# A change to a kernel

A Trainium2 kernel in Tile. Each change is traced through the code before it is run; then its result is given, and at the end why.

## The inputs

From the reference program:

~~~python
D_MODEL = 2048
BATCH = 1
SEQ = 256
DEPTH = 1
HEAD_DIM = 64
ATTN_HEADS = D_MODEL // 128
KV_HEADS = ATTN_HEADS // 4
Q_DIM = ATTN_HEADS * HEAD_DIM
KV_DIM = KV_HEADS * HEAD_DIM
WINDOW = 128
ATTN_BLOCK = 128
ROPE_THETA = 10000.0
D_INNER = D_MODEL
SSM_HEAD_DIM = 64
SSM_HEADS = D_INNER // SSM_HEAD_DIM
SSM_GROUPS = 4
D_STATE = 128
CONV_WIDTH = 4
CHUNK = 128
CONV_DIM = D_INNER + 2 * SSM_GROUPS * D_STATE
FFN_HIDDEN = -(-(8 * D_MODEL) // (3 * 256)) * 256
PLE_DIM = 256
IN_DIM = Q_DIM + 2 * KV_DIM + D_INNER + CONV_DIM + SSM_HEADS + 2 * D_MODEL
NORM_EPS = 1e-6
SSM_NORM_EPS = 1e-5
ATTN_WIDTH = D_MODEL // 2
N_Q_HEADS = ATTN_WIDTH // HEAD_DIM
N_KV_HEADS = N_Q_HEADS // 4
GQA_GROUP = N_Q_HEADS // N_KV_HEADS
N_BRANCH = 3
CMP_LEN = 32
CMP_STRIDE = 16
CMP_OVERLAP = CMP_LEN // CMP_STRIDE
SLC_LEN = 64
SLC_TOPK = 16
WINDOW_2 = 512
Q_BLOCK = 64
CONV_CHANNELS = D_MODEL - ATTN_WIDTH
CONV_TAPS = 31
D_MIX = ATTN_WIDTH + CONV_CHANNELS
FFN_CONV_TAPS = 3
def setup_inputs(seed=0):
    out = dict(first_inputs(seed))
    for name, value in second_inputs(seed + 1).items():
        if name != "x":
            out[name + "_2"] = value
    return out
def setup_inputs(seed=0):
    import zlib
    import numpy as np
    out = dict(_drawn_inputs(seed))
    spreads = {}
    factors = {'conv_b': 3.386,
     'd_skip': 3.203,
     'sinks': 7.612,
     'g_ple': 6.527,
     'mix_norm_g_2': 5.321,
     'cmp_pos_2': 2.846,
     'conv_b_2': 20.484,
     'conv_ln_g_2': 18.064,
     'conv_ln_b_2': 37.871,
     'ffn_norm_g_2': 3.89,
     'ffn_conv_b_2': 22.066,
     'final_norm_g_2': 22.075}
    for name, (base, spread) in spreads.items():
        noise = np.random.default_rng([zlib.crc32(name.encode()), seed]).standard_normal(out[name].shape)
        drawn = base * np.exp(spread * noise) if base else spread * noise
        out[name] = __import__('jax').numpy.asarray(drawn.astype(out[name].dtype))
    for name, factor in factors.items():
        out[name] = (out[name] * factor).astype(out[name].dtype)
    return out
~~~

## The kernel

This version passes the check below. Parts that the changes do not touch are left out, as marked.

~~~python
import math
from contextlib import ExitStack
import numpy as np
import concourse.bass as bass
import concourse.tile as tile
from concourse import mybir
F32 = mybir.dt.float32
F32R = mybir.dt.float32r
I32 = mybir.dt.int32
AF = mybir.ActivationFunctionType
OP = mybir.AluOpType
AX = mybir.AxisListType
D = 2048
T = 256
# ... lines 15 to 29 left out
def constants():
# ... lines 31 to 40 left out
    half = 32
    c[:, C_FQ:C_FQ + half] = (np.float32(10000.0) **
                              (-np.arange(half, dtype=np.float32) * np.float32(2.0) / np.float32(64)))[None]
# ... lines 44 to 46 left out
    nf = np.maximum(n, 1).astype(np.float32)
    large = 16 + (np.log(nf / np.float32(16)) / np.float32(math.log(8.0)) * np.float32(16)).astype(np.int32)
# ... lines 49 to 53 left out
class Kernel:
    def __init__(self, ctx, tc, I, out, dbg=None):
        self.tc, self.nc, self.I, self.out, self.dbg = tc, tc.nc, I, out, dbg or {}
        pool = lambda name, bufs, **k: ctx.enter_context(tc.tile_pool(name=name, bufs=bufs, **k))
        self.cp = pool("const", 1)
        self.wp = pool("weights", 3)
        self.up = pool("units", 1)
        self.tp = pool("temps", 1)
# ... lines 62 to 71 stand in the diff
    def half(self, store, j, tag="u"):
        if j // 2 not in store:
            store[j // 2] = self.u([128, 2, T], tag=tag)
        return store[j // 2][:, j % 2]
    def t(self, tag, shape=(128, T), dt=F32):
        size, bufs = self.TEMPS[tag]
        shape = list(shape)
        assert 4 * math.prod(shape[1:]) <= size
        return self.tp.tile(shape, dt, name="t_" + tag, tag="t_" + tag, bufs=bufs)
    def p(self, tag="o"):
        return self.ps.tile([128, 512], F32, name="p_" + tag, tag="p_" + tag, bufs=self.BANKS[tag])
    def after(self, made, ref):
        self.tc.add_manual_dep(made.ins, ref.ins.name,
                               mybir.DependencyInfo(mybir.DependencyClass.NoSync, mybir.DependencyReason.DATA))
        return made
    def const(self, name, shape, dt=F32):
        return self.cp.tile(list(shape), dt, name=name)
    def load_split(self, src, kc, nf, pairs=False):
        nc = self.nc
        with self.tc.high_priority(offset=self.wprio):
# ... lines 92 to 103 left out
            if pairs:
                for k in range(kc):
                    a = v[0][:, k].rearrange("p (e i d) -> p e i d", e=2, i=4)
                    h, l = (x[:, k].rearrange("p (i e d) -> p e i d", e=2, i=4) for x in v[1:])
                    nc.scalar.activation(h, a, AF.Copy)
                    nc.vector.tensor_tensor(l, a, h.bitcast(F32), op=OP.subtract)
            else:
                nc.scalar.activation(v[1], v[0], AF.Copy)
                nc.vector.tensor_tensor(v[2], v[0], v[1].bitcast(F32), op=OP.subtract)
        return v[1], v[2]
    def rows(self, w, k0, kc, c0, n):
        return w[k0 * 128:(k0 + kc) * 128, c0:c0 + n].rearrange("(k p) n -> p k n", p=128)
    def lin(self, w, c0, nt, ops, evac, k0=0):
        nc = self.nc
        K = len(ops)
        for g in range(0, nt, 2):
            n = min(2, nt - g)
            o = [self.p() for _ in range(n)]
            for kc in range(0, K, 4):
                m = min(4, K - kc)
                wh, wl = self.load_split(self.rows(w, k0 + kc, m, c0 + g * 128, n * 128), m, n * 128)
                for j in range(n):
                    for k in range(m):
# ... lines 127 to 134 stand in the diff
    def lin_nat(self, srcs, nf, ops, evac):
        nc = self.nc
        K = len(ops)
        o = [self.p() for _ in range(2)]
        step = max(1, min(4, 1024 // nf))
        for kc in range(0, K, step):
            wh, wl = self.load_split(srcs(kc, step), step, nf)
            for t in range(2):
                for k in range(step):
                    x = ops[kc + k]
                    xh, xl = x[:, t * 128:t * 128 + 128], x[:, T + t * 128:T + t * 128 + 128]
# ... lines 146 to 153 stand in the diff
            s = self.t("ht")
            if scale is None:
                nc.scalar.activation(s, o[:, T:], AF.Copy)
                nc.vector.tensor_tensor(s, o[:, :T], s, op=OP.add)
            else:
                nc.scalar.activation(s, o[:, T:], AF.Copy, scale=scale)
                nc.vector.scalar_tensor_tensor(s, o[:, :T], scale, s, op0=OP.mult, op1=OP.add)
        return s
    def scaled(self, o, R, scale=None, out=None):
        s = self.half_sum(o, scale)
        out = s if out is None else out
        self.last = self.nc.gpsimd.tensor_tensor(out, s, R, op=OP.mult)
        return out
    def split(self, op, src, g=None):
        nc = self.nc
        if g is None:
            nc.scalar.activation(op[:, :T], src, AF.Copy)
            nc.vector.tensor_tensor(op[:, T:], src, op[:, :T].bitcast(F32), op=OP.subtract)
        else:
            nc.scalar.activation(op[:, :T], src, AF.Identity, scale=g)
# ... lines 174 to 186 left out
        nc.gpsimd.tensor_tensor(acc, acc, q, op=OP.add)
# ... lines 188 to 197 left out
        for _ in range(2):
# ... lines 199 to 203 left out
    def rstd(self, ssq, n, eps, pre=None):
# ... lines 205 to 213 left out
    def norm(self, acc, n, eps, pre=None):
        with self.tc.high_priority(offset=self.eprio):
            ssq = self.t("n", (128, 2))
            self.sum_tokens(acc, ssq)
            return self.rstd(ssq, n, eps, pre)
    def bcast(self, v, scale=1.0):
        nc = self.nc
        with self.tc.high_priority(offset=self.eprio):
            p = self.p()
            for t in range(2):
                nc.tensor.matmul(p[:, t * 128:t * 128 + 128], v[:, t:t + 1].to_broadcast([128, 128]), self.ident,
                                 start=True, stop=True)
            r = self.t("R")
            nc.scalar.activation(r, p[:, :T], AF.Copy, scale=scale)
        return r
    def setup(self):
        nc, I = self.nc, self.I
        x = I["x"][0]
        self.ident = self.const("ident", (128, 128))
# ... lines 233 to 237 left out
        self.freq, self.bd = c(C_FQ, 32), c(C_BD, 8)
        self.cm = c(C_CM, 32).rearrange("p (t n) -> p t n", t=2)
        self.at, self.V = {}, {}
# ... lines 241 to 246 left out
        self.ones = self.const("ones", (128, 2))
        nc.vector.memset(self.ones, 1.0)
        self.hT = [self.const(f"h{k}", (128, T)) for k in range(KT)]
        self.acc = [self.const(f"acc{i}", (128, T)) for i in range(2)]
    def vectors(self, b):
        nc = self.nc
        v = self.t("q5", (128, 128))
        n = 0
        for name, r, m in VECS[b]:
# ... lines 256 to 260 left out
            else:
                src = src[0].rearrange("j (r p) -> (j r) p", p=128)
            nc.gpsimd.dma_start(v[n:n + m], src[r:r + m])
# ... lines 264 to 270 stand in the diff
    def g(self, name, i):
        b, n = self.at[name, i]
        return self.V[b][:, n:n + 1]
    def first_norm(self):
        nc = self.nc
        ops = []
        for k in range(KT):
            p = self.p()
            for t in range(2):
# ... lines 280 to 286 stand in the diff
                nc.scalar.activation(self.xn[t][c], self.xn[t][c], AF.Square, accum_out=ss[:, t, c:c + 1])
        ssq = self.t("n", (128, 2))
        nc.vector.tensor_reduce(ssq, ss, axis=AX.X, op=OP.add)
        self.rn = self.const("rn", (128, 2))
        nc.vector.tensor_copy(self.rn, self.rstd(ssq, D, 1e-6))
        self.R = self.bcast(self.rn)
        return ops
    def silu_half(self, x, out):
        nc = self.nc
        t = self.t("f1")
        nc.scalar.activation(t, x, AF.Tanh)
        nc.vector.scalar_tensor_tensor(out, t, 1.0, x, op0=OP.add, op1=OP.mult)
    def dt_part(self, ops):
        nc, I = self.nc, self.I
        w = I["w_in"][0]
        b = self.const("hb", (128, 3, 32))
        for i, n in enumerate(("dt_bias", "a_log", "d_skip")):
            nc.gpsimd.dma_start(b[:, i], bass.AP(tensor=I[n].tensor, offset=I[n].offset, ap=[[0, 128], [1, 32]]))
        x = self.t("d", (128, 2, 32))
        def evac(t, o):
            nc.vector.scalar_tensor_tensor(x[:, t], o, self.rn[:, t:t + 1], b[:, 0], op0=OP.mult, op1=OP.add)
        self.lin_nat(lambda k, m: self.rows(w, k, m, DT0, 32), 32, ops, evac)
        dt = self.const("dt", (128, 2, 32))
        f = lambda n: self.t("d", (128, 2, 32))
        ax, q, s, s2, pl = f("d1"), f("d2"), f("d3"), f("d4"), f("d5")
        nc.vector.scalar_tensor_tensor(ax, x, -1.0, x, op0=OP.mult, op1=OP.max)
        nc.scalar.activation(q, ax, AF.Exp, scale=-1.0)
        nc.vector.tensor_scalar(s, q, 2.0, None, op0=OP.add)
        nc.vector.reciprocal(s, s)
        nc.vector.tensor_tensor(s, s, q, op=OP.mult)
        nc.vector.tensor_tensor(s2, s, s, op=OP.mult)
        nc.vector.tensor_scalar(pl, s2, 2.0 / 17, None, op0=OP.mult)
        for c in (15, 13, 11, 9, 7, 5, 3):
            nc.vector.scalar_tensor_tensor(pl, pl, 2.0 / c, s2, op0=OP.add, op1=OP.mult)
        nc.vector.scalar_tensor_tensor(pl, pl, 2.0, s, op0=OP.add, op1=OP.mult)
        nc.vector.scalar_tensor_tensor(dt, x, 0.0, pl, op0=OP.max, op1=OP.add)
        an = f("d6")
        nc.scalar.activation(an[:, 0], b[:, 1], AF.Exp)
        a = self.const("a", (128, 2, 32))
        nc.vector.scalar_tensor_tensor(a, dt, -1.0, an[:, 0:1].to_broadcast([128, 2, 32]), op0=OP.mult, op1=OP.mult)
        self.dt, self.a = dt, a
        self.dsk = self.const("dsk", (128, 16))
        v = b[:, 2].rearrange("p (j e) -> p j e", e=2)
        for e in range(2):
            nc.vector.tensor_copy(self.dsk[e * 64:e * 64 + 64], v[e * 64:e * 64 + 64, :, e])
        p = self.p("S")
        nc.tensor.matmul(p[:, :32], self.strict, a[:, 0], start=True, stop=True)
        self.ds = self.const("ds", (128, 32))
        nc.scalar.activation(self.ds, p[:, :32], AF.Exp)
    def xbc_part(self, ops):
        nc = self.nc
        w = self.I["w_in"][0]
        self.xsT = [None] * 16
        self.xd = [[None] * 4 for _ in range(2)]
        self.BC = [None] * 8
        store = {}
        def evac(j, o):
            xp = self.t("xp", (128, T + 4))
            nc.gpsimd.memset(xp[:, :4], 0.0)
            self.scaled(o, self.R, out=xp[:, 4:])
            acc = self.t("cv")
            cw = lambda i: self.g("conv_w", i * 24 + j)
            nc.scalar.activation(acc, xp[:, 4:], AF.Identity, scale=cw(3), bias=self.g("conv_b", j))
            for i in (2, 1, 0):
                nc.vector.scalar_tensor_tensor(acc, xp[:, i + 1:i + 1 + T], cw(i), acc, op0=OP.mult, op1=OP.add)
            y = self.half(store, j, "C" if j >= 16 else "u")
            self.silu_half(acc, y)
            if j >= 16:
                self.BC[j - 16] = y
                return
            self.xsT[j] = y
# ... lines 358 to 372 stand in the diff
        self.yT = [None] * 16
        for g in range(4):
            BT, CT = self.BC[g], self.BC[4 + g]
            p = self.p("S")
            for c in range(2):
                s = slice(c * 128, c * 128 + 128)
                nc.tensor.matmul(p[:, s], BT[:, s], CT[:, s], start=True, stop=True)
            nc.tensor.transpose(p[:, 256:384], BT[:, :128], self.ident)
            cb = self.t("cb", (128, 2, 128))
            nc.vector.tensor_tensor(cb, p[:, :256].rearrange("s (c l) -> s c l", c=2),
                                    self.tri[:, None, :].to_broadcast([128, 2, 128]), op=OP.mult)
            bn = self.t("q5", (128, 128))
            nc.scalar.activation(bn, p[:, 256:384], AF.Copy)
            xd2 = self.t("sb", (128, 8, 64))
            nc.gpsimd.tensor_tensor(xd2, self.xd[0][g], self.ds[:, 8 * g:8 * g + 8, None].to_broadcast([128, 8, 64]),
                                    op=OP.mult)
            p = self.p("V")
            nc.tensor.matmul(p, bn, xd2.rearrange("s h p -> s (h p)"), start=True, stop=True)
            st = self.t("sb", (128, 512))
            nc.scalar.activation(st, p, AF.Copy)
            for q in range(2):
                hq = g * 8 + q * 4
                M = [None, None]
                for c in range(2):
                    ta = self.t("ta", (128, 4, 128))
# ... lines 398 to 426 left out
    def rope_tables(self):
        nc, I = self.nc, self.I
# ... lines 429 to 433 left out
        ang, ni, nf, r = f("r1"), f("r2", I32), f("r3"), f("r4")
# ... lines 435 to 449 left out
        nc.scalar.activation(h, r, AF.Sin, scale=0.5)
        nc.vector.tensor_tensor(h, h, h, op=OP.mult)
        nc.vector.tensor_scalar(self.cos, h, -2.0, 1.0, op0=OP.mult, op1=OP.add)
    def rope(self, dst, src, t, heads):
# ... lines 454 to 458 left out
        for out, p, q, op in ((lo, a, b, OP.subtract), (hi, b, a, OP.add)):
            x = self.t("f1", (128, 8, 32))[:, :heads]
            y = self.t("f1", (128, 8, 32))[:, :heads]
# ... lines 462 to 466 left out
    def qkv_part(self, ops):
# ... lines 468 to 470 left out
        self.kT = [self.half(ks, i, "B") for i in range(2)]
        self.qT = [self.half(qs, i, "C") for i in range(8)]
        self.vn = [self.const(f"vn{t}", (128, 256)) for t in range(2)]
        def evac_q(half):
            def evac(t, o):
                s = self.u([128, 8, 64], tag="B")
# ... lines 477 to 486 stand in the diff
            nc.scalar.activation(s[:, :4].rearrange("t h d -> t (h d)"), o[:, :256], AF.Identity, scale=self.rn[:, t:t + 1])
# ... lines 488 to 497 stand in the diff
    def loc(self, h):
        return (h // 8) * 4 + h % 4, (h // 4) % 2, h // 8
    def attention(self):
        nc, I = self.nc, self.I
        sk = self.const("sk", (128, 2, 16))
        nc.gpsimd.dma_start(sk[:, 0], bass.AP(tensor=I["sinks"].tensor, offset=I["sinks"].offset, ap=[[0, 128], [1, 16]]))
        nc.vector.tensor_scalar(sk[:, 1], sk[:, 0], -1.0, None, op0=OP.mult)
        self.aop = []
        for kv in range(4):
            an = self.t("sb", (128, 2, 4, 64))
            for t, h0, hs in ((0, kv * 4, 4), (1, kv * 4, 2), (1, kv * 4 + 2, 2)):
                n = 128 + 128 * t
                p = self.p("S")
                for i in range(hs):
                    qt, e, kt = self.loc(h0 + i)
                    pe = slice(e * 64, e * 64 + 64)
                    nc.tensor.matmul(p[:, i * n:i * n + n], self.qT[qt][pe, t * 128:t * 128 + 128], self.kT[kt][pe, :n],
                                     start=True, stop=True)
                s = self.t("ta", (128, hs, n))
                nc.vector.tensor_tensor(s, p.rearrange("q (h k) -> q h k", h=hs),
                                        self.am[:, None, 256 - n:].to_broadcast([128, hs, n]), op=OP.add)
                sm = self.t("sm", (128, 4, 4))
                m, tot = sm[:, 0, :hs], sm[:, 2, :hs]
                nc.vector.tensor_reduce(m, s, axis=AX.X, op=OP.max, negate=True)
                nc.vector.tensor_tensor(m, m, sk[:, 1, h0:h0 + hs], op=OP.min)
                nc.vector.tensor_tensor(sm[:, 1, :hs], m, sk[:, 0, h0:h0 + hs], op=OP.add)
                nc.scalar.activation(sm[:, 1, :hs], sm[:, 1, :hs], AF.Exp)
                for i in range(hs):
                    nc.scalar.activation(s[:, i], s[:, i], AF.Exp, bias=m[:, i:i + 1], accum_out=tot[:, i:i + 1])
                nc.vector.tensor_tensor(tot, tot, sm[:, 1, :hs], op=OP.add)
# ... lines 528 to 538 left out
                d = an[:, t, h0 - kv * 4:h0 - kv * 4 + hs]
                nc.vector.tensor_tensor(d, p[:, :hs * 64].rearrange("q (h d) -> q h d", h=hs),
                                        tot[:, :, None].to_broadcast([128, hs, 64]), op=OP.mult)
            for i in range(2):
                self.aop.append(self.attn_op(an[:, :, 2 * i:2 * i + 2]))
    def attn_op(self, an):
        nc = self.nc
        p = self.p("T")
        for t in range(2):
            nc.tensor.transpose(p[:, t * 128:t * 128 + 128], an[:, t].rearrange("q h d -> q (h d)"), self.ident)
        op = self.new_op("C")
        nc.scalar.activation(op[:, :T], p[:, :T], AF.Copy)
        nc.vector.tensor_tensor(op[:, T:], p[:, :T], op[:, :T].bitcast(F32), op=OP.subtract)
        return op
    def z_part(self, ops):
        nc = self.nc
        def evac(j, o):
            z = self.scaled(o, self.R, 0.5)
            y = self.yT[j]
            self.silu_half(z, z)
# ... lines 559 to 565 stand in the diff
        sg, mop, ta, sgs, tas = {}, {}, {}, {}, {}
        def tanh_gate(j, o, dst, store, tag):
            z = self.scaled(o, self.R, 0.5)
            dst[j] = self.half(store, j, tag)
            nc.scalar.activation(dst[j], z, AF.Tanh)
        def evac_oa(j, o):
            s = self.half_sum(o, 0.5)
            nc.vector.scalar_tensor_tensor(ta[j], ta[j], 1.0, s, op0=OP.add, op1=OP.mult)
        for j in range(0, 16, 2):
            self.lin(w, GA0 + j * 128, 2, ops, lambda i, o: tanh_gate(j + i, o, ta, tas, "A"))
# ... lines 576 to 578 left out
        def evac_os(j, o):
            z = self.scaled(o, self.Rs)
            nc.vector.scalar_tensor_tensor(z, sg[j], 1.0, z, op0=OP.add, op1=OP.mult)
            nc.gpsimd.tensor_tensor(z, z, ta[j], op=OP.add)
# ... lines 583 to 585 left out
    def residual(self, o, j):
        nc = self.nc
        s = self.half_sum(o)
        with self.tc.high_priority(offset=self.eprio):
            nc.vector.tensor_tensor(self.hT[j], self.hT[j], s, op=OP.add)
    def out_part(self, w, ops, gname, last=True, k0=0):
        nxt = [None] * 16
        def evac(j, o):
            self.residual(o, j)
            if last:
                self.add_square(self.acc[0], self.hT[j], j == 0)
# ... lines 597 to 615 stand in the diff
                c = (half * HALF + j) * 128
                self.lin(I["w_gate"][0], c, 2, ops, lambda i, o: evac_gate(j + i, o))
                self.lin(I["w_up"][0], c, 2, ops, lambda i, o: evac_up(j + i, o))
            nxt = self.out_part(I["w_down"][0], act, gname, last=half == 1, k0=half * HALF)
# ... lines 620 to 638 stand in the diff
            s = self.half_sum(o, 0.5)
            h = self.hT[j]
            nc.vector.scalar_tensor_tensor(s, ta[j], 1.0, s, op0=OP.add, op1=OP.mult)
            nc.vector.tensor_tensor(h, h, s, op=OP.add)
            self.add_square(self.acc[0], h, j == 0)
            nc.scalar.activation(h, h, AF.Identity, scale=self.g("g_final", j))
            xop[j] = self.split(self.new_op("C" if j < 4 else "u"), h, self.g("mix_norm_g_2", j))
            self.add_square(self.acc[1], h, j == 0)
# ... lines 647 to 658 stand in the diff
            self.nc.gpsimd.tensor_tensor(self.hT[j], self.hT[j], self.R1, op=OP.mult)
    def conv_part(self, ops):
# ... lines 661 to 663 left out
        def evac_a(j, o):
            a_[j] = self.scaled(o, self.R, 0.5, out=self.t("f1"))
        def evac_g(j, o):
            z = self.scaled(o, self.R, 0.5)
            self.mark = nc.scalar.activation(z, z, AF.Tanh)
            x = self.u([128, 288])
            self.after(nc.gpsimd.memset(x[:, :32], 0.0), self.mark)
# ... lines 671 to 675 left out
    def conv_taps(self):
        nc = self.nc
        self.cv = [None] * 8
# ... lines 679 to 698 left out
    def conv_norm(self):
# ... lines 700 to 706 left out
        R = self.bcast(self.norm(self.acc[1], 1024, 1e-6))
# ... lines 708 to 716 left out
        nc, I = self.nc, self.I
# ... lines 718 to 732 left out
    def load_bias(self, half):
        d = self.toeplitz
        for i in range(half * 4, half * 4 + 4):
            self.bias[i] = self.u([128, 2, 256], tag="A")
            self.nc.gpsimd.dma_start(self.bias[i], bass.AP(tensor=d.tensor, offset=d.offset + i * 2 * 384,
                                                           ap=[[1, 128], [384, 2], [1, 256]]))
    def kv_part(self, ops):
        nc, I = self.nc, self.I
        w = I["w_in_2"][0]
        pos = self.const("pos", (128, 2, 32))
        pn = self.t("q5", (64, 64))
        self.after(nc.gpsimd.dma_start(pn, I["cmp_pos_2"][0].rearrange("a l d -> (a l) d")), self.mark)
        p = self.p("S")
        for e in range(2):
            nc.tensor.transpose(p[:64, e * 64:e * 64 + 64], pn, self.ident[:64, :64])
        nc.vector.tensor_copy(pos[:64].rearrange("d a l -> d (a l)"), p[:64, :64])
        nc.gpsimd.dma_start(pos[64:], pos[:64])
        kvT = [[self.u([128, 2, T]) for _ in range(2)] for _ in range(2)]
        def evac_c(a):
            def evac(j, o):
                x = self.scaled(o, self.R)
                self.mark = self.last
                for b in range(2):
                    nc.gpsimd.tensor_tensor(kvT[a][b][:, j].rearrange("p (m i) -> p m i", i=16),
# ... lines 757 to 764 stand in the diff
        def evac_k(dst):
            def evac(j, o):
                self.scaled(o, self.R, out=dst[j])
            return evac
        self.lin(w, KS0, 2, ops, evac_k(self.ksT))
        self.lin(w, KW0, 2, ops, evac_k(self.kwT))
        self.vsw = [self.u([128, 512]) for _ in range(2)]
        def evac_v(t, o):
            nc.scalar.activation(self.vsw[t], o, AF.Identity, scale=self.rn[:, t:t + 1])
        self.lin_nat(lambda k, m: [self.rows(w, k, m, VS0, 256), self.rows(w, k, m, VW0, 256)], 512, ops, evac_v)
        self.gt = self.const("gt", (128, 2, 48))
        def evac_g(t, o):
            z = self.t("d", (128, 48))
            nc.vector.tensor_scalar(z, o, self.rn[:, t:t + 1], 0.5, op0=OP.mult, op1=OP.mult)
# ... lines 779 to 829 stand in the diff
        qs = {}
        self.qT = [self.half(qs, i, "A") for i in range(8)]
        self.aop = []
        for half in range(2):
            o = [self.p() for _ in range(4)]
            for kc in range(0, KT, 2):
                wh, wl = self.load_split(self.rows(w, kc, 2, half * 512, 512), 2, 512, pairs=True)
                for j in range(4):
                    for k in range(2):
                        s = slice(j * 128, j * 128 + 128)
                        self.mm2(o[j], wh[:, k, s], wl[:, k, s], ops[kc + k], kc + k == 0, kc + k == KT - 1)
            for j in range(4):
# ... lines 842 to 855 stand in the diff
        s = self.t("q5", (128, 8, 16))
        self.after(nc.gpsimd.memset(s, 0.0), self.mark)
        ps = [self.p("S")[:, :128].rearrange("q (h n) -> q h n", h=8) for _ in range(2)]
        for i in range(8):
            qt, e, kt = self.loc(half * 8 + i)
            pe = slice(e * 64, e * 64 + 64)
            nc.tensor.matmul(ps[e][:, i, :n], self.qT[qt][pe, t * 128:t * 128 + 128], self.kc[pe, kt, :n], start=True, stop=True)
        for i in range(0, 8, 2):
            b = self.bias[(half * 8 + i) // 2]
            nc.vector.tensor_tensor(s[:, i:i + 2, :n], ps[i // 4][:, i:i + 2, :n], b[:, :, c0::-16], op=OP.add)
        sm = self.t("sm", (128, 2, 8))
        m, r = sm[:, 0], sm[:, 1]
        v = s[:, :, :n]
        bc = lambda x: x[:, :, None].to_broadcast([128, 8, n])
        nc.vector.tensor_reduce(m, v, axis=AX.X, op=OP.max, negate=True)
        nc.vector.tensor_tensor(v, v, bc(m), op=OP.add)
        nc.scalar.activation(v, v, AF.Exp)
        nc.vector.tensor_reduce(r, v, axis=AX.X, op=OP.add)
        nc.vector.reciprocal(r, r)
        nc.vector.tensor_tensor(r, r, self.gt[:, t, half * 24:half * 24 + 24:3], op=OP.mult)
        nc.vector.tensor_tensor(v, v, self.cm[:, t, None, :n].to_broadcast([128, 8, n]), op=OP.mult)
        nc.vector.tensor_tensor(v, v, bc(r), op=OP.mult)
        p = self.p("T")
        nc.tensor.transpose(p[:, :128], s.rearrange("q h n -> q (h n)"), self.ident)
        pt = self.t("q5", (128, 128))
# ... lines 881 to 890 stand in the diff
        sm = self.t("sm", (128, 2, 4, 2))
        pv = self.p("V")
        pv4 = pv.rearrange("q (h b d) -> q h b d", h=4, b=2)
        for a in range(0, 4, hs):
            p = self.p("S")
            p4 = p.rearrange("q (h b k) -> q h b k", h=hs, b=2)
            s = self.t("ta", (128, hs, 2, n))
            for i in range(hs):
                h = kv * 4 + a + i
                qt, e, kt = self.loc(h)
                pe = slice(e * 64, e * 64 + 64)
                q = self.qT[qt][pe, t * 128:t * 128 + 128]
                for b, k in enumerate((self.ksT, self.kwT)):
                    nc.tensor.matmul(p4[:, i, b], q, k[kt][pe, :n], start=True, stop=True)
            h = kv * 4 + a
            if t:
                bias = self.bias[h // 2][:, h % 2, ::-1]
                nc.vector.tensor_tensor(s[:, 0], p4[:, 0], bias[:, None].to_broadcast([128, 2, n]), op=OP.add)
# ... lines 909 to 912 left out
            m = sm[:, 0, a:a + hs].rearrange("q h b -> q (h b)")
            r = sm[:, 1, a:a + hs].rearrange("q h b -> q (h b)")
            nc.vector.tensor_reduce(m, s3, axis=AX.X, op=OP.max, negate=True)
            for i in range(2 * hs):
# ... lines 917 to 919 left out
            for i in range(4):
                nc.tensor.transpose(p[:, i * 128:i * 128 + 128], s2[:, i * 128:i * 128 + 128], self.ident)
            nc.scalar.activation(s2, p, AF.Copy)
            c = n // 128
            for i in range(4):
                u, k = divmod(i, c)
                b = u % 2
                nc.tensor.matmul(pv4[:, a + u // 2, b], s2[:, i * 128:i * 128 + 128],
                                 self.vsw[k][:, b * 256 + kv * 64:b * 256 + kv * 64 + 64], start=k == 0, stop=k == c - 1)
        r = sm[:, 1]
        nc.vector.reciprocal(r, r)
        g = self.gt[:, t, kv * 12:kv * 12 + 12].rearrange("q (h b) -> q h b", b=3)
# ... lines 932 to 948 stand in the diff
                nc.vector.scalar_tensor_tensor(c, x[:, 2:2 + T], cw(0), c, op0=OP.mult, op1=OP.add)
                return c
            def evac_gate(j, o):
                av[j] = self.t("f1")
                conv(HT + half * HALF + j, o, av[j])
                nc.scalar.activation(av[j], av[j], AF.Silu)
            def evac_a(j, o):
                c = conv(half * HALF + j, o, self.t("cv"))
                nc.gpsimd.tensor_tensor(c, c, av[j], op=OP.mult)
                act[j] = self.split(self.act_op(j), c)
            for j in range(0, HALF, 2):
                c = (half * HALF + j) * 128
                self.lin(I["w_up_2"][0], HID + c, 2, ops, lambda i, o: evac_gate(j + i, o))
                self.lin(I["w_up_2"][0], c, 2, ops, lambda i, o: evac_a(j + i, o))
            if half == 0:
                self.out_part(I["w_down_2"][0], act, None, last=False)
        return act
    def finish(self, act):
        nc, I = self.nc, self.I
        yn = [[self.u([128, 512]) for _ in range(4)] for _ in range(2)]
        def evac(j, o):
            self.residual(o, j)
            h = self.hT[j]
            self.add_square(self.acc[0], h, j == 0)
            v = self.t("f1")
            nc.scalar.activation(v, h, AF.Identity, scale=self.g("final_norm_g_2", j))
            for t in range(2):
                p = self.p("ST"[t])
# ... lines 977 to 982 stand in the diff
                y = yn[t][c]
                if t == 0:
                    nc.scalar.activation(y, y, AF.Identity, scale=r[:, t:t + 1])
# ... lines 986 to 988 left out
    def run(self):
        I = self.I
# ... lines 991 to 999 stand in the diff
        self.vectors(2)
        self.z_part(ops)
# ... lines 1002 to 1005 left out
            self.vectors(b)
        ops = self.ple(nxt)
# ... lines 1008 to 1014 stand in the diff
        with self.tc.high_priority(offset=self.eprio):
            cop = self.conv_norm()
# ... lines 1017 to 1020 left out
_INS = ["x", "p", "positions", "g_mix", "w_in", "conv_w", "conv_b", "dt_bias", "a_log", "d_skip", "g_ssd", "sinks",
        "w_attn_br", "w_ssd_br", "w_o", "g_ffn", "w_gate", "w_up", "w_down", "g_ple", "w_ple_gate", "w_ple_proj",
        "g_final", "rel_bias_2", "mix_norm_g_2", "w_in_2", "cmp_pos_2", "cmp_w1_2", "cmp_w2_2", "conv_w_2",
        "conv_b_2", "conv_ln_g_2", "conv_ln_b_2", "w_out_2", "ffn_norm_g_2", "w_up_2", "ffn_conv_w_2",
        "ffn_conv_b_2", "w_down_2", "final_norm_g_2"]
def program(nc, I, out, dbg=None):
# ... lines 1027 to 1032 left out
    arrays, I = {}, {}
# ... lines 1034 to 1038 left out
        I[n] = nc.dram_tensor(f"in_{n}", a.shape, mybir.dt.from_np(a.dtype), kind="ExternalInput").ap()
# ... lines 1040 to 1043 left out
~~~

## The check

Each version is built for the chip and then run in the instruction-level simulator with its race detector on. The run must end, and the outputs must be finite and agree with the reference within bounds. A version can fail by a data race, a semaphore race, a deadlock, NaN or inf, wrong values, a read of memory that it has not written, or a refusal by the build. The simulator fills memory that was never written with NaN and refuses most reads of bytes that still belong to an earlier tile. Tile gives a tile its slot at its first write; tiles of one tag take their slots in the order in which the code first writes them, while other ready work may be reordered; a deadlock over slots is found when the kernel is built.

## Change 1, to the kernel above

~~~diff
--- before.py
+++ after.py
@@ -62,10 +62,11 @@
         self.ps = pool("psum", 1, space=bass.MemoryType.PSUM)
         self.dp = pool("scratch", 1, space=bass.MemoryType.DRAM)
         self.wprio = 6000
+        self.pending = []
         self.eprio = 2000
     UNITS = {"u": 28, "A": 8, "B": 4, "C": 8}
-    TEMPS = {"ht": (1024, 6), "f1": (1024, 6), "cv": (1024, 2), "xp": (1056, 3), "R": (1024, 3), "ta": (2048, 4),
-             "sb": (2048, 3), "cb": (1024, 1), "q5": (512, 6), "d": (256, 12), "n": (32, 16), "sm": (64, 6)}
+    TEMPS = {"ht": (1024, 5), "f1": (1024, 6), "cv": (1024, 2), "xp": (1056, 3), "R": (1024, 3), "ta": (2048, 4),
+             "sb": (2048, 4), "cb": (1024, 1), "q5": (512, 6), "d": (256, 12), "n": (32, 16), "sm": (64, 6)}
     BANKS = {"o": 4, "S": 2, "T": 1, "V": 1}
     def u(self, shape, dt=F32, tag="u"):
         return self.up.tile(shape, dt, name="unit" + tag, tag="u" + tag, bufs=self.UNITS[tag])
@@ -127,8 +128,9 @@
                         x = ops[kc + k]
                         s = slice(j * 128, j * 128 + 128)
                         self.mm2(o[j], wh[:, k, s], wl[:, k, s], x, kc + k == 0, kc + k == K - 1)
+            self.flush()
             for j in range(n):
-                evac(g + j, o[j])
+                self.later(evac(g + j, o[j]))
     def mm2(self, o, wh, wl, x, first, last):
         self.nc.tensor.matmul(o, wh, x, start=first, stop=False)
         self.nc.tensor.matmul(o[:, T:], wl, x[:, :T], start=False, stop=last)
@@ -146,8 +148,16 @@
                     nc.tensor.matmul(o[t][:, :nf], xh, wh[:, k], start=kc + k == 0, stop=False)
                     nc.tensor.matmul(o[t][:, :nf], xl, wh[:, k], start=False, stop=False)
                     nc.tensor.matmul(o[t][:, :nf], xh, wl[:, k], start=False, stop=kc + k == K - 1)
+        self.flush()
         for t in range(2):
-            evac(t, o[t][:, :nf])
+            self.later(evac(t, o[t][:, :nf]))
+    def later(self, f):
+        if f is not None:
+            self.pending.append(f)
+    def flush(self):
+        todo, self.pending = self.pending, []
+        for f in todo:
+            f()
     def half_sum(self, o, scale=None):
         nc = self.nc
         with self.tc.high_priority(offset=self.eprio):
@@ -264,7 +274,7 @@
             for i in range(m):
                 self.at[name, r + i] = b, n + i
             n += m
-        p = self.p()
+        p = self.p("S")
         nc.tensor.transpose(p[:, :n], v[:n], self.ident[:n, :n])
         self.V[b] = self.const(f"V{b}", (128, n))
         nc.vector.tensor_scalar(self.V[b], p[:, :n], 0.5 if b in HALVED else 1.0, None, op0=OP.mult)
@@ -280,7 +290,7 @@
                 nc.tensor.transpose(p[:, t * 128:t * 128 + 128],
                                     self.xn[t][k // 4][:, (k % 4) * 128:(k % 4) * 128 + 128], self.ident)
             ops.append(self.split(self.new_op(), p[:, :T], self.g("g_mix", k)))
-            nc.scalar.activation(self.hT[k], p[:, :T], AF.Copy)
+            nc.vector.tensor_copy(self.hT[k], p[:, :T])
         ss = self.t("n", (128, 2, 4))
         for t in range(2):
             for c in range(4):
@@ -358,15 +368,18 @@
             if j % 4 == 0:
                 for c in range(2):
                     self.xd[c][j // 4] = self.u([128, 8, 64], tag="A")
-            p = self.p()
-            for c in range(2):
-                nc.tensor.transpose(p[:, c * 128:c * 128 + 128], y[:, c * 128:c * 128 + 128], self.ident)
-            hs = 2 * (j % 4)
-            for c in range(2):
-                d = self.xd[c][j // 4][:, hs:hs + 2]
-                nc.vector.tensor_tensor(d, p[:, c * 128:c * 128 + 128].rearrange("s (h p) -> s h p", h=2),
-                                        self.dt[:, c, 2 * j:2 * j + 2, None].to_broadcast([128, 2, 64]), op=OP.mult)
+            def natural():
+                p = self.p()
+                for c in range(2):
+                    nc.tensor.transpose(p[:, c * 128:c * 128 + 128], y[:, c * 128:c * 128 + 128], self.ident)
+                hs = 2 * (j % 4)
+                for c in range(2):
+                    d = self.xd[c][j // 4][:, hs:hs + 2]
+                    nc.vector.tensor_tensor(d, p[:, c * 128:c * 128 + 128].rearrange("s (h p) -> s h p", h=2),
+                                            self.dt[:, c, 2 * j:2 * j + 2, None].to_broadcast([128, 2, 64]), op=OP.mult)
+            return natural
         self.lin(w, X0 + 2048, 8, ops, lambda j, o: evac(16 + j, o))
+        self.dt_part(ops)
         self.lin(w, X0, 16, ops, evac)
     def ssd(self):
         nc = self.nc
@@ -477,10 +490,14 @@
                 nc.scalar.activation(s.rearrange("t h d -> t (h d)"), o, AF.Identity, scale=self.rn[:, t:t + 1])
                 r = self.u([128, 8, 64], tag="B")
                 self.rope(r.rearrange("t (i e) d -> t e i d", e=2), s, t, 8)
-                for i in range(4):
+                def transposes():
                     p = self.p()
-                    nc.tensor.transpose(p[:, :128], r[:, 2 * i:2 * i + 2], self.ident)
-                    nc.scalar.activation(self.qT[half * 4 + i][:, t * 128:t * 128 + 128], p[:, :128], AF.Copy, scale=0.125)
+                    for i in range(4):
+                        nc.tensor.transpose(p[:, i * 128:i * 128 + 128], r[:, 2 * i:2 * i + 2], self.ident)
+                    for i in range(4):
+                        nc.scalar.activation(self.qT[half * 4 + i][:, t * 128:t * 128 + 128], p[:, i * 128:i * 128 + 128],
+                                             AF.Copy, scale=0.125)
+                return transposes
             return evac
         def evac_kv(t, o):
             s = self.u([128, 8, 64], tag="B")
@@ -488,10 +505,13 @@
             nc.scalar.activation(self.vn[t], o[:, 256:512], AF.Identity, scale=self.rn[:, t:t + 1])
             r = s[:, 4:]
             self.rope(r, s[:, :4], t, 4)
-            for i in range(2):
+            def transposes():
                 p = self.p()
-                nc.tensor.transpose(p[:, :128], r[:, 2 * i:2 * i + 2], self.ident)
-                nc.scalar.activation(self.kT[i][:, t * 128:t * 128 + 128], p[:, :128], AF.Copy)
+                for i in range(2):
+                    nc.tensor.transpose(p[:, i * 128:i * 128 + 128], r[:, 2 * i:2 * i + 2], self.ident)
+                for i in range(2):
+                    nc.scalar.activation(self.kT[i][:, t * 128:t * 128 + 128], p[:, i * 128:i * 128 + 128], AF.Copy)
+            return transposes
         self.lin_nat(lambda k, m: self.rows(w, k, m, K0, 512), 512, ops, evac_kv)
         for half in range(2):
             self.lin_nat(lambda k, m: self.rows(w, k, m, Q0 + 512 * half, 512), 512, ops, evac_q(half))
@@ -559,7 +579,9 @@
             nc.gpsimd.tensor_tensor(y, y, z, op=OP.mult)
             self.add_square(self.acc[0], y, j == 0)
         self.lin(self.I["w_in"][0], Z0, 16, ops, evac)
-        self.Rs = self.bcast(self.norm(self.acc[0], D, 1e-5), 0.5)
+        def norm():
+            self.Rs = self.bcast(self.norm(self.acc[0], D, 1e-5), 0.5)
+        self.later(norm)
     def mix_part(self, ops):
         nc, I = self.nc, self.I
         w = I["w_in"][0]
@@ -597,19 +619,20 @@
                 nxt[j] = self.split(self.new_op(), self.hT[j], self.g(gname, j))
         self.lin(w, 0, 16, ops, evac, k0=k0)
         if last:
-            self.nrm = self.norm(self.acc[0], D, 1e-6)
+            self.later(self.next_R)
         return nxt
+    def next_R(self):
+        self.R = self.bcast(self.norm(self.acc[0], D, 1e-6))
     def ffn(self, ops, gname):
         nc, I = self.nc, self.I
-        R = self.bcast(self.nrm)
         for half in range(2):
             act, sg = [None] * HALF, {}
             def evac_gate(j, o):
-                z = self.scaled(o, R)
+                z = self.scaled(o, self.R)
                 sg[j] = self.t("f1")
                 self.mark = nc.scalar.activation(sg[j], z, AF.Silu)
             def evac_up(j, o):
-                z = self.scaled(o, R)
+                z = self.scaled(o, self.R)
                 nc.gpsimd.tensor_tensor(z, z, sg[j], op=OP.mult)
                 act[j] = self.split(self.act_op(j), z)
             for j in range(0, HALF, 2):
@@ -620,19 +643,18 @@
         return nxt
     def ple(self, ops):
         nc, I = self.nc, self.I
-        R = self.bcast(self.nrm)
         pT, store = [], {}
         pn = [self.half(store, i, "B") for i in range(2)]
         for t in range(2):
             self.after(nc.gpsimd.dma_start(pn[t], I["p"][0, 0, t * 128:t * 128 + 128]), self.mark)
         for k in range(2):
-            p = self.p()
+            p = self.p("S")
             for t in range(2):
                 nc.tensor.transpose(p[:, t * 128:t * 128 + 128], pn[t][:, k * 128:k * 128 + 128], self.ident)
             pT.append(self.split(self.new_op("B"), p[:, :T]))
         ta, xop = {}, [None] * 16
         def evac_gate(j, o):
-            z = self.scaled(o, R, 0.5)
+            z = self.scaled(o, self.R, 0.5)
             ta[j] = self.t("f1")
             nc.scalar.activation(ta[j], z, AF.Tanh)
         def evac_p(j, o):
@@ -647,12 +669,14 @@
         for j in range(0, 16, 2):
             self.lin(I["w_ple_gate"][0], j * 128, 2, ops, lambda i, o: evac_gate(j + i, o))
             self.lin(I["w_ple_proj"][0], j * 128, 2, pT, lambda i, o: evac_p(j + i, o))
-        r1 = self.norm(self.acc[0], D, 1e-6)
-        r2 = self.norm(self.acc[1], D, 1e-6, pre=r1)
-        with self.tc.high_priority(offset=self.eprio):
-            nc.vector.tensor_tensor(self.rn, r1, r2, op=OP.mult)
-        self.R = self.bcast(self.rn)
-        self.R1 = self.bcast(r1)
+        def norms():
+            r1 = self.norm(self.acc[0], D, 1e-6)
+            r2 = self.norm(self.acc[1], D, 1e-6, pre=r1)
+            with self.tc.high_priority(offset=self.eprio):
+                nc.vector.tensor_tensor(self.rn, r1, r2, op=OP.mult)
+            self.R = self.bcast(self.rn)
+            self.R1 = self.bcast(r1)
+        self.later(norms)
         return xop
     def scale_residual(self):
         for j in range(16):
@@ -757,8 +781,15 @@
                                             x.rearrange("p (m i) -> p m i", i=16),
                                             pos[:, a, None, b * 16:b * 16 + 16].to_broadcast([128, 16, 16]), op=OP.add)
             return evac
+        self.kc = self.const("kc", (128, 2, 16))
+        self.kvT = kvT
+        b = self.compress_weights(0)
         self.lin(w, KC0, 2, ops, evac_c(0))
+        self.compress(0, *b)
+        b = self.compress_weights(1)
         self.lin(w, VC0, 2, ops, evac_c(1))
+        self.vb = [self.u([128, 8, 64]) for _ in range(2)]
+        self.compress(1, *b)
         ks, kw = {}, {}
         self.ksT = [self.half(ks, i) for i in range(2)]
         self.kwT = [self.half(kw, i) for i in range(2)]
@@ -779,51 +810,48 @@
             nc.scalar.activation(z, z, AF.Tanh)
             nc.vector.tensor_scalar(self.gt[:, t], z, 1.0, 0.5, op0=OP.add, op1=OP.mult)
         self.lin_nat(lambda k, m: self.rows(w, k, m, G0, 48), 48, ops, evac_g)
-        self.kvT = kvT
-    def compress(self):
-        nc, I = self.nc, self.I
-        self.kc = self.const("kc", (128, 2, 16))
-        self.vb = [self.u([128, 8, 64]) for _ in range(2)]
-        b1 = [self.t("ta", (128, 4, 128)) for _ in range(4)]
-        for b in b1:
+    def compress_weights(self, a):
+        nc, I = self.nc, self.I
+        w1 = I["cmp_w1_2"][0, a].rearrange("(l d) o -> d l o", d=64)
+        b1 = [self.u([128, 4, 128], tag="A") for _ in range(8)]
+        b2 = self.t("q5", (128, 128))
+        for b in b1 + [b2]:
             self.after(nc.gpsimd.memset(b, 0.0), self.mark)
-        b2 = self.t("q5", (128, 128))
-        self.after(nc.gpsimd.memset(b2, 0.0), self.mark)
-        for a in range(2):
-            w1 = I["cmp_w1_2"][0, a].rearrange("(l d) o -> d l o", d=64)
-            w2 = I["cmp_w2_2"][0, a]
+        for e in range(2):
+            pe = slice(e * 64, e * 64 + 64)
+            nc.sync.dma_start(b2[pe, pe], I["cmp_w2_2"][0, a])
+        for c in range(8):
             for e in range(2):
-                nc.sync.dma_start(b2[e * 64:e * 64 + 64, e * 64:e * 64 + 64], w2)
-            p = self.p("V")
-            for c in range(8):
-                b = b1[c % 4]
+                pe = slice(e * 64, e * 64 + 64)
+                nc.sync.dma_start(b1[c][pe, :, pe], w1[:, 4 * c:4 * c + 4])
+        return b1, b2
+    def compress(self, a, b1, b2):
+        nc = self.nc
+        p = self.p("V")
+        for l in range(32):
+            x = self.kvT[a][l // 16].rearrange("p t (m i) -> p t m i", i=16)
+            x = x[:, :, l // 16:l // 16 + 15, l % 16]
+            nc.tensor.matmul(p[:, :30], b1[l // 4][:, l % 4], x, start=l == 0, stop=l == 31)
+        z = self.t("d", (128, 30))
+        nc.scalar.activation(z, p[:, :30], AF.Copy, scale=0.5)
+        hcmp = self.t("d", (128, 2, 15))
+        t = self.t("d", (128, 30))
+        nc.scalar.activation(t, z, AF.Tanh)
+        nc.vector.scalar_tensor_tensor(hcmp.rearrange("p a n -> p (a n)"), t, 1.0, z, op0=OP.add, op1=OP.mult)
+        p = self.p("T")
+        if a == 0:
+            nc.tensor.matmul(p[:, :30], b2, hcmp.rearrange("p a n -> p (a n)"), start=True, stop=True)
+            nc.vector.tensor_copy(self.kc[:, :, :15], p[:, :30].rearrange("p (a n) -> p a n", a=2))
+        else:
+            for i in range(2):
+                r = self.t("q5", (128, 8, 16))
+                self.after(nc.gpsimd.memset(r, 0.0), self.mark)
+                nc.gpsimd.tensor_copy(r[:, :, :15], hcmp[:, i, None].to_broadcast([128, 8, 15]))
+                nc.tensor.matmul(p[:, i * 128:i * 128 + 128], r.rearrange("p h n -> p (h n)"), b2, start=True, stop=True)
+                v = p[:, i * 128:i * 128 + 128].rearrange("p (e d) -> p e d", e=2)
                 for e in range(2):
-                    nc.sync.dma_start(b[e * 64:e * 64 + 64, :, e * 64:e * 64 + 64], w1[:, 4 * c:4 * c + 4])
-                for i in range(4):
-                    l = 4 * c + i
-                    x = self.kvT[a][l // 16].rearrange("p t (m i) -> p t m i", i=16)
-                    x = x[:, :, l // 16:l // 16 + 15, l % 16]
-                    nc.tensor.matmul(p[:, :30], b[:, i], x, start=l == 0, stop=l == 31)
-            z = self.t("d", (128, 30))
-            nc.scalar.activation(z, p[:, :30], AF.Copy, scale=0.5)
-            hcmp = self.t("d", (128, 2, 15))
-            t = self.t("d", (128, 30))
-            nc.scalar.activation(t, z, AF.Tanh)
-            nc.vector.scalar_tensor_tensor(hcmp.rearrange("p a n -> p (a n)"), t, 1.0, z, op0=OP.add, op1=OP.mult)
-            p = self.p("T")
-            if a == 0:
-                nc.tensor.matmul(p[:, :30], b2, hcmp.rearrange("p a n -> p (a n)"), start=True, stop=True)
-                nc.vector.tensor_copy(self.kc[:, :, :15], p[:, :30].rearrange("p (a n) -> p a n", a=2))
-            else:
-                for i in range(2):
-                    r = self.t("q5", (128, 8, 16))
-                    self.after(nc.gpsimd.memset(r, 0.0), self.mark)
-                    nc.gpsimd.tensor_copy(r[:, :, :15], hcmp[:, i, None].to_broadcast([128, 8, 15]))
-                    nc.tensor.matmul(p[:, i * 128:i * 128 + 128], r.rearrange("p h n -> p (h n)"), b2, start=True, stop=True)
-                    v = p[:, i * 128:i * 128 + 128].rearrange("p (e d) -> p e d", e=2)
-                    for e in range(2):
-                        nc.vector.tensor_tensor(self.vb[i][:, 4 * e:4 * e + 4], v[:, e:e + 1].to_broadcast([128, 4, 64]),
-                                                self.bd[:, 4 * e:4 * e + 4, None].to_broadcast([128, 4, 64]), op=OP.mult)
+                    nc.vector.tensor_tensor(self.vb[i][:, 4 * e:4 * e + 4], v[:, e:e + 1].to_broadcast([128, 4, 64]),
+                                            self.bd[:, 4 * e:4 * e + 4, None].to_broadcast([128, 4, 64]), op=OP.mult)
     def q_part(self, ops):
         nc = self.nc
         w = self.I["w_in_2"][0]
@@ -842,14 +870,16 @@
                 self.scaled(o[j], self.R, 0.125, out=self.qT[half * 4 + j])
             if half:
                 self.load_bias(1)
-            oc = [self.cmp_branch(half, t) for t in range(2)]
+            ans = [self.t("sb", (128, 2, 4, 64)) for _ in range(2)]
+            for t in range(2):
+                self.cmp_branch(half, t, ans)
             for kv in (2 * half, 2 * half + 1):
-                an = self.t("sb", (128, 2, 4, 64))
+                an = ans[kv % 2]
                 for t in range(2):
-                    self.nsa(kv, t, an[:, t], oc[t][:, (kv % 2) * 4:(kv % 2) * 4 + 4])
+                    self.nsa(kv, t, an[:, t])
                 for i in range(2):
                     self.aop.append(self.attn_op(an[:, :, 2 * i:2 * i + 2]))
-    def cmp_branch(self, half, t):
+    def cmp_branch(self, half, t, ans):
         nc = self.nc
         n = 15 if t else 7
         c0 = 255 - (31 if t else 159)
@@ -881,10 +911,9 @@
         nc.scalar.activation(pt, p[:, :128], AF.Copy)
         p = self.p("T")
         nc.tensor.matmul(p, pt, self.vb[half].rearrange("p h d -> p (h d)"), start=True, stop=True)
-        oc = self.u([128, 8, 64])
-        nc.scalar.activation(oc.rearrange("q h d -> q (h d)"), p, AF.Copy)
-        return oc
-    def nsa(self, kv, t, d, oc):
+        for i in range(2):
+            nc.scalar.activation(ans[i][:, t].rearrange("q h d -> q (h d)"), p[:, i * 256:i * 256 + 256], AF.Copy)
+    def nsa(self, kv, t, d):
         nc = self.nc
         n = 128 + 128 * t
         hs = 2 - t
@@ -932,17 +961,16 @@
         nc.vector.tensor_tensor(r, r, g[:, :, 1:], op=OP.mult)
         w = self.t("sb", (128, 4, 2, 64))
         nc.vector.tensor_tensor(w, pv4, r[:, :, :, None].to_broadcast([128, 4, 2, 64]), op=OP.mult)
-        nc.gpsimd.tensor_tensor(d, w[:, :, 0], oc, op=OP.add)
+        nc.gpsimd.tensor_tensor(d, d, w[:, :, 0], op=OP.add)
         nc.gpsimd.tensor_tensor(d, d, w[:, :, 1], op=OP.add)
     def ffn2(self, ops):
         nc, I = self.nc, self.I
-        R = self.bcast(self.nrm)
         for half in range(2):
             act, av = [None] * HALF, {}
             def conv(j, o, c):
                 x = self.t("xp", (128, T + 4))
                 nc.gpsimd.memset(x[:, :4], 0.0)
-                self.scaled(o, R, out=x[:, 4:])
+                self.scaled(o, self.R, out=x[:, 4:])
                 cw = lambda i: self.g("ffn_conv_w_2", i * 88 + j)
                 nc.scalar.activation(c, x[:, 4:], AF.Identity, scale=cw(2), bias=self.g("ffn_conv_b_2", j))
                 nc.vector.scalar_tensor_tensor(c, x[:, 3:3 + T], cw(1), c, op0=OP.mult, op1=OP.add)
@@ -977,6 +1005,7 @@
                 nc.tensor.transpose(p[:, :128], v[:, t * 128:t * 128 + 128], self.ident)
                 nc.vector.tensor_copy(yn[t][j // 4][:, (j % 4) * 128:(j % 4) * 128 + 128], p[:, :128])
         self.lin(I["w_down_2"][0], 0, 16, act, evac, k0=HALF)
+        self.flush()
         r = self.norm(self.acc[0], D, 1e-6)
         for c in range(4):
             for t in range(2):
@@ -991,9 +1020,8 @@
         self.setup()
         ops = self.first_norm()
         self.vectors(1)
-        self.dt_part(ops)
+        self.xbc_part(ops)
         self.rope_tables()
-        self.xbc_part(ops)
         self.ssd()
         self.qkv_part(ops)
         self.attention()
@@ -1008,7 +1036,6 @@
         self.conv_part(ops)
         self.kv_part(ops)
         self.bias_part()
-        self.compress()
         self.conv_taps()
         self.q_part(ops)
         self.scale_residual()
~~~

### Trace

1. The diff, hunk by hunk.
 - `__init__` gains `self.pending`. Temps `ht` goes from 6 to 5 slots and `sb` from 3 to 4.
 - `lin` and `lin_nat` call `self.flush()` after their matmuls, then store what each `evac` returns through `self.later`. New `later` and `flush`.
 - `vectors` takes its PSUM tile from `S`. `first_norm` copies hT on VectorE.
 - `xbc_part`: the transposes and the dt multiply move into a returned closure `natural`. `dt_part` is called between the two `lin` calls.
 - `qkv_part`: the q and k transposes move into returned closures, with one bank per closure.
 - `z_part`, `out_part`, `ple`: norms are deferred by `later`, and ffn, ple and ffn2 read `self.R`. The ple transposes use `S`.
 - `kv_part`: compression is split into `compress_weights` (8 `A` units and one `q5`) and `compress`, called after each `lin`.
 - `q_part`, `cmp_branch`, `nsa`: the compressed branch is written straight into two `sb` tiles.
 - `finish` gains a flush. `run` reorders dt/xbc/rope and drops `compress`.

2. Space. `ht` loses 1024 bytes per partition and `sb` gains 2048, so growth is 1 KiB. That is small, and the total cannot be formed from the printed lines. The four-slot change alone proves nothing.

3. `first_norm` copy: `nc.vector.tensor_copy(self.hT[k], p[:, :T])` is a VectorE read of PSUM in fp32, 256 columns, written to SBUF. The Trainium skill's PSUM page lets VectorE read PSUM, so the operands are legal. ScalarE reads the same bank in `split`; Tile orders same-bank accesses of two engines.

4. Does moving `dt_part` leave `self.dt` unwritten when read? The first `lin` covers j = 16..23, whose evac returns at `self.BC[j - 16] = y; return`, so None is stored nowhere. `dt_part` then runs its `lin_nat` and sets `self.dt`. The first `natural` closure runs at the second flush of the later `lin`. It reads `self.dt` after that assignment. Closed by the call order in `xbc_part`.

5. Do the closures capture the right j and y? `natural` is defined inside `evac(j, o)`, whose locals are new per call. `y` and `j` are not rebound afterwards. Late binding does no harm here.

6. When does each `natural` run? Take `self.lin(w, X0, 16, ops, evac)`, with g = 0, 2, ..., 14.
 - g = 0: flush finds nothing; evac 0 and 1 are appended.
 - g = 2: flush runs naturals 0 and 1; evac 2 and 3 are appended.
 - g = 8: flush runs 6 and 7; 8 and 9 are appended.
 - g = 14: flush runs 12 and 13; evac 14 and 15 are appended, and `lin` returns.
 On return two closures, j = 14 and 15, are still pending.

7. Does anything flush them before `ssd`? `run` reads `self.xbc_part(ops)`, `self.rope_tables()`, `self.ssd()`. `flush` is a new method, called only in `lin`, `lin_nat` and `finish`. The left-out lines are unchanged, so they cannot call a method that did not exist. The printed head of `ssd` goes straight to `self.yT = [None] * 16` and the group loop. Matmuls there are issued directly, with no `lin`. No flush comes between.

8. What does `ssd` read at g = 3? `nc.gpsimd.tensor_tensor(xd2, self.xd[0][g], self.ds[...]...)` takes the whole `[128, 8, 64]` tile `xd[0][3]`. Naturals 12 and 13 wrote heads hs = 0..1 and 2..3. Natural 14 writes hs = 4..5 and natural 15 writes hs = 6..7, but both come later in program order. Heads 4..7 of `xd[0][3]`, 256 fp32 elements per partition, are unwritten at this read. Tile builds dependencies from the order of the traced instructions. The late write therefore becomes a write after this read, not its source. Heads 4..7 of the slot hold either the never-written fill or an earlier tile's bytes; the lines that would tell are left out. Each case is a read of data the tile never received, certain on every schedule.

9. The same question for `qkv_part`. The `evac_kv` closures are flushed by the Q half 0 `lin_nat`, and the half 0 closures by the half 1 `lin_nat`. The half 1 closures for t = 0 and 1 stay pending. `run` then calls `attention`, which has no `lin`. At kv = 2, h = 8, `loc(8)` gives (4, 0, 1), so the matmul reads `self.qT[4]`. Its unit, store[2] of tag `C`, has had no write at all: qT[4..7] are written only by those closures, flushed by `z_part`. This tile has no first write before its read. If the builder gives no slot on a read, this place could surface at build as a refusal or as a slot wait: the eight `new_op("C")` of `attn_op` are written earlier in code order than the qT units. The root is again a read before its write.

10. The deferred norms. `z_part` leaves `norm` pending; `self.Rs` is used in `evac_os`, after other `lin` groups that flush. `next_R` runs at the flush of the first `lin` of ffn, before its evac reads `self.R`. In `ple`, the closure is flushed by the first gate `lin`, before `evac_gate`. The `ple` closure `norms` is flushed in `conv_part`; `scale_residual` reads `self.R1` much later, after `q_part`. These are consistent.

11. Does overwriting `self.R` early harm a late reader? The name is rebound only after the matmuls of the next `lin`, and each earlier evac has already been traced with the old tile. `add_square` for the previous phase precedes the norm. No fault here.

12. Compression. `self.kvT = kvT` precedes both `compress` calls, `self.kc` is created first, and `self.vb` is created before `compress(1, ...)`. `pos` is loaded earlier. Each evac_c returns None, so kvT is fully written before `compress`. The matmul views reach l//16 + 15 columns, the same as before. Eight `A` units for a = 0 must be free. They are released by the second set, whose memsets follow the first matmuls only in code order of last use; `load_bias` units also use `A`, and its first call is in left-out lines. This stays undecided.

13. `nsa` now adds onto `d`, which `cmp_branch` wrote for both t through `ans[i][:, t]`, with p columns i*256..i*256+255 matching heads 4i..4i+3. Two `ans` and one `w` fit in four `sb` slots. Values agree.

14. Weighing. Reads precede their writes in program order: heads 4..7 of `xd[0][3]` in `ssd`, then `qT[4..7]` in `attention`. The first is met first and is certain. The forecast is a read of memory that was never written or still holds another tile's data. The lesser alternatives are a build refusal or slot deadlock over qT, or the fill being reported as NaN.

Verdict before the run: it reads memory that it has not written, or goes out of bounds (chance of passing: 3 in 100).

### Result

The version read memory that it had not written, or went out of bounds.

~~~text
RuntimeError: Attempt to read data for sbuf tensor unitA_1793 (id: 320) accessed memory that's partially uninitialized
~~~

## Trying a fix

Step 8 found this: `unitA_1793` is an `A` unit, as `xd[0][3]` is, and its "partially uninitialized" bytes fit heads 4..7. A flush must follow the last `lin` of `xbc_part`. Step 9's `qT[4..7]` has the same slip, so `qkv_part` needs one after its loop.

~~~diff
--- before.py
+++ after.py
@@ -382,4 +382,5 @@
         self.dt_part(ops)
         self.lin(w, X0, 16, ops, evac)
+        self.flush()
     def ssd(self):
         nc = self.nc
@@ -516,4 +517,5 @@
         for half in range(2):
             self.lin_nat(lambda k, m: self.rows(w, k, m, Q0 + 512 * half, 512), 512, ops, evac_q(half))
+        self.flush()
     def loc(self, h):
         return (h // 8) * 4 + h % 4, (h // 4) % 2, h // 8
~~~

Both flushes trace the pending closures before `ssd` and `attention`, so all of `xd` and `qT` is written before it is read. No tile is added, and each closure's `o` bank can follow evacuated ones. In `qkv_part` the four `B` slots suffice by the printed order. The other deferred calls are norms flushed by the next `lin`. What remains is a hidden slot deadlock, in the `A` units of compression or the total space; the build reached simulation, which weighs against both. Chance of passing: 88 in 100.

The patched version passed the check.

The two runs together bear out that the last closures of `xbc_part` have to be traced before `ssd`; that those of `qkv_part` have to be traced before `attention` rests on the printed code. The patched version was not run on a chip. The patch cures the fault and keeps the deferral inside each `lin` chain. Only the last pair of closures in `xbc_part` and in `qkv_part` is no longer traced behind the matmuls of a later phase; the deferred norms still are. Calls in `run` before `self.ssd()` and `self.attention()` would serve too. The `qkv_part` flush was not tested alone.

## Why change 1 failed

A deferred write must be issued before its reader in program order, since Tile builds dependencies from the traced order. The order of the calls in `run` puts `ssd` before the next flush. Before the change the transposes and the multiply by `self.dt` ran inside `evac`, so `lin` could not return with them outstanding. By the code a chip would be harmed: heads 4..7 of `xd[0][3]` would hold stale bytes and enter the matmul. That was not run there.

The trace in hindsight. The forecast was right. Steps 6 to 8 decided it. The message calls the bytes of the `A` unit partially uninitialized, which fits step 8. It also settles step 14's doubt about a report as NaN or a build refusal over `qT`: the build finished. Step 9's second fault is real by the code but was masked; the patched version removes it with the flush after the loop of `qkv_part`. Step 12 left the `A` slots undecided because the first `load_bias` call is not printed; the passing run shows no deadlock there. Its wording that the first set is "released by the second set" is false: the matmuls of `self.compress(0, *b)` are the last use of the first set, they stand in the code before `compress_weights(1)`, and the memsets of the second set wait for them where they take the same slots.

To carry over. When evacuation work is turned into closures flushed by the next `lin`, count what is still pending as each phase returns, and check that a flush comes in program order before the first reader of what the closures write. This is easiest to miss where the reader's phase has no `lin` of its own, such as `ssd` or `attention`, but a phase that reads before its first flush has the same fault.
